# A change to a kernel

A Trainium2 kernel in raw Bass. Each change is traced through the code before it is run; then its result is given, and at the end why.

## The inputs

From the reference program:

~~~python
D_MODEL = 1024
BATCH = 1
SEQ = 256
DEPTH = 2
N_MIXERS = 2
PLE_DIM = 256
FFN_HIDDEN = ((8 * D_MODEL // 3 + 255) // 256) * 256
DA_HEADS = 8
DA_HEAD_DIM = D_MODEL // (2 * DA_HEADS)
Q_BLOCK = 128
NA_HEADS = 16
NA_HEAD_DIM = D_MODEL // NA_HEADS
GRID_W = 64
NA_KR = 8
NA_KC = 16
NORM_EPS = 1e-6
SUBLN_EPS = 1e-5
N_HEADS = 16
HEAD_DIM = D_MODEL // N_HEADS
HD = N_HEADS * HEAD_DIM
D_FF = ((8 * D_MODEL + 3 * 256 - 1) // (3 * 256)) * 256
BLOCK_Q = 128
N_A = DEPTH // 2
N_B = DEPTH - N_A
EPS = 1e-6
_drawn_inputs = setup_inputs
def setup_inputs(seed=0):
    out = dict(first_inputs(seed))
    for name, value in second_inputs(seed + 1).items():
        if name != "x":
            out[name + "_2"] = value
    return out
def setup_inputs(seed=0):
    import zlib
    import numpy as np
    out = dict(_drawn_inputs(seed))
    spreads = {}
    factors = {'norm_ple': 5.791,
     'da_lambda_k1': 8.0,
     'da_lambda_q2': 8.0,
     'na_b_qkv': 3.836,
     'attn_norm_g_2': 2.789,
     'shared_norm_g_2': 3.397,
     'shared_b_f_2': 5.372,
     'shared_k_norm_g_2': 8.0,
     'fox_q_norm_g_2': 8.0,
     'ple_norm_g_2': 8.0}
    for name, (base, spread) in spreads.items():
        noise = np.random.default_rng([zlib.crc32(name.encode()), seed]).standard_normal(out[name].shape)
        drawn = base * np.exp(spread * noise) if base else spread * noise
        out[name] = __import__('jax').numpy.asarray(drawn.astype(out[name].dtype))
    for name, factor in factors.items():
        out[name] = (out[name] * factor).astype(out[name].dtype)
    return out
~~~

## The kernel

This version passes the check below. Parts that the changes do not touch are left out, as marked.

~~~python
from contextlib import ExitStack
import math
import concourse.bass as bass
from concourse import mybir
F32 = mybir.dt.float32
F32R = mybir.dt.float32r
BF16 = mybir.dt.bfloat16
ALU = mybir.AluOpType
ACT = mybir.ActivationFunctionType
AX_X = mybir.AxisListType.X
P = 128
S = 256
T = S // P
D = 1024
KB = D // P
F = 2816
GC_COLS = 256
NG = F // GC_COLS
PD = 256
HG = 4
L_DA, L_NA, L_SB, L_FX = range(4)
LAYERS = 4
SCALE = 0.125
LAM_INIT = 0.8 - 0.6 * math.exp(-0.3 * 0)
MASKED = -1e30
RPB_ROW = 64
EPS = 1e-6
SUB_EPS = 1e-5
RING = 6
AHEAD = RING - 2
LO_AHEAD = AHEAD - 1
U_QKV = 0
QK_UNITS, V_UNITS = KB // 2, KB // 4
GROUP_UNITS = QK_UNITS + V_UNITS
U_WO = U_QKV + HG * GROUP_UNITS
SIDE_SLOT = U_WO + 6
U_GU0 = U_WO + KB
U_FFN = U_GU0 + 4
U_DOWN_LAST = U_FFN + 6 * (NG - 1)
U_PROJ = U_DOWN_LAST + 2
U_GATE = U_PROJ + 2
UNITS = U_GATE + KB
G_WO, G_DOWN, G_GATE, GROUPS = 4, 5, 6, 7
def count(labels):
    return {x: n + 1 for n, x in enumerate(labels)}
PE_STEPS = {
# ... lines 47 to 51 left out
ACT_STEPS = {
    L_DA: [["evacqk"], ["turnqk"], [], ["exp0"], ["exp1"], ["turnp0"], ["pv0", "turnp1"], ["pv1*"], ["turno*"]],
    L_NA: [["evacqk"], ["turnqk"], [], ["exp0"], ["exp1"], ["turnp0"], ["turnp1"], ["pvt*"]],
    L_SB: [["evacqk"], ["turnqk"], [], ["exp0"], ["exp1"], ["turnp0"], ["turnp1"], ["pvt*"]],
    L_FX: [["evacqk"], [], ["turnqk"], [], ["exp0", "exp1+"], ["turnp0"], ["turnp1"], ["pvt*"]],
}
DVE_STEPS = {
    L_DA: [[], ["turnqk"], ["evacv", "scores0"], ["scores1"], ["post0"], ["post1"], ["pv0", "turnp1"], ["pv1*"],
           ["turno*"]],
    L_NA: [["evacqk"], ["turnqk"], ["evacv", "scores0"], ["scores1"], ["post0"], ["turnp0", "post1"], ["turnp1"],
           ["pvt*"]],
    L_SB: [[], [], ["evacv", "scores0"], ["scores1"], ["post0"], ["post1", "turnp0"], ["turnp1"], ["pvt*"]],
    L_FX: [["evacqk"], ["headnorm"], ["evacv"], ["scores0"], ["scores1", "post0"], ["turnp0", "post1"], ["turnp1"],
           ["pvt*"]],
}
def steps(tables, L, s, behind=False):
    found = []
    for j in range(HG)[::-1]:
        r = s - GROUP_UNITS * j - QK_UNITS
        if L == L_FX and j == 0 and r > 0:
            r = r - 1 if r > 1 else -1
        if 0 <= r < len(tables[L]):
            for name in tables[L][r]:
                late = name.endswith("+") or name.endswith("*") and j < HG - 1
                if late == behind:
                    found.append((name.rstrip("+*"), j))
    return found
def keys(L, t):
    return P if L >= L_SB and t == 0 else S
def split_scores(L):
    return L < L_SB
def p_blocks(L, t):
    n = keys(L, t) // P
    if L == L_DA:
        return [(0, b, k) for b in range(2) for k in range(n)]
    return [(q, b, k) for q in range(2) for b in range(2) for k in range(n)]
FORGET = {2: "flog", 3: "flogB", 5: "flogT", 6: "fcum"}
def halves_at(r):
    return (2 * r, 2 * r + 1)
def turn_events():
    ev = []
    for L in range(LAYERS):
# ... lines 94 to 120 left out
EV_LIST = turn_events()
EV = {x: n for n, x in enumerate(EV_LIST)}
SPLIT = count([x for x in EV_LIST if x[0] in ("x", "o", "g", "side") or x[0] == "qk" and split_scores(x[1])])
NORMS = [(L, n) for L in range(2) for n in range(3)] + [(1, 3)] + [(L, n) for L in range(2, 4) for n in range(3)]
NORM = count(NORMS)
SUMS = {x: n for n, x in enumerate(NORMS)}
ATT = count([(L, j, t) for L in range(LAYERS) for j in range(HG) for t in range(T)])
SOFT = count([(L, j, t) for L in (L_DA, L_NA, L_FX) for j in range(HG) for t in range(T)])
GAIN_MIX, GAIN_FFN, GAIN_PLE = [0, 8, 48, 56], [16, 24, 64, 72], [32, 40, 80, 88]
GAIN_SHARED, GAIN_SUB, GAIN_K, GAIN_Q, GAIN_FINAL, GAIN_ROWS = 96, 104, 105, 106, 107, 115
def halves(q):
    return q // 2, q % 2
# ... lines 133 to 152 left out
def build(nc, a, out):
    ctx = ExitStack()
    with ctx:
        def sb(name, shape, dt=F32):
            return ctx.enter_context(nc.sbuf_tensor(name, shape, dt))
        def ps(name, shape):
            return ctx.enter_context(nc.psum_tensor(name, shape, F32))
        def sem(name):
            return ctx.enter_context(nc.semaphore(name))
# ... lines 162 to 175 left out
        qkv = sb("qkv", [P, 2, T, 768])
# ... lines 177 to 179 left out
        bias = sb("bias", [P, T, HG, 1024])
        o = sb("o", [P, T, 256])
        nab = sb("nab", [P, 2, 768])
        fin_gain = sb("fin_gain", [P, D])
        qk32 = fin_gain[:, :].rearrange("p (k c) -> p k c", k=4)
        ident = sb("ident", [P, P])
        gain_rows = sb("gain_rows", [P, P])
        gain = sb("gain", [P, GAIN_ROWS])
        junk = sb("junk", [P, D], BF16)
        ss = sb("ss", [P, len(NORMS), T])
        v2 = sb("v2", [P, T])
        rstd = sb("rstd", [P, len(NORMS), T])
        powm = sb("powm", [P, 8])
        mx = sb("mx", [P, T, 4])
        sums = sb("sums", [P, T, 4])
        rsum = sb("rsum", [P, T, 4])
        lamc = sb("lamc", [P, T, 2])
        ss_o = sb("ss_o", [P, T, 2])
        r_o = sb("r_o", [P, T, 2])
        ss_h = sb("ss_h", [P, T, 8])
        r_h = sb("r_h", [P, T, 8])
        lam_in = sb("lam_in", [P, 4, 64])
        lam = sb("lam", [P, 4])
        strict = sb("strict", [P, S])
        incl = sb("incl", [P, P])
# ... lines 205 to 218 left out
        rpb_dram = nc.dram_tensor("rpb_scratch", (120, 2, RPB_ROW), F32, kind="Internal").ap()
        nfc_dram = nc.dram_tensor("nfc_scratch", (16, S), F32, kind="Internal").ap()
        acc = [ps(f"acc{b}", [P, 512]) for b in range(4)]
# ... lines 222 to 226 left out
        bank_out = [sem(f"bank_out{b}") for b in range(4)]
# ... lines 228 to 239 left out
        scaled_ready = sem("scaled_ready")
        ss_ready, rstd_ready, fin_ready = sem("ss_ready"), sem("rstd_ready"), sem("fin_ready")
        scores_done, z_ready, mx_ready, e_ready = (sem("scores_done"), sem("z_ready"), sem("mx_ready"),
                                                   sem("e_ready"))
        p_ready = sem("p_ready")
        a_ready, sp_ready, arg_ready = sem("a_ready"), sem("sp_ready"), sem("arg_ready")
        so_ready, ro_ready = sem("so_ready"), sem("ro_ready")
        rpb_load, rpb_store = sem("rpb_load"), sem("rpb_store")
        bias_ready, rpb_in = sem("bias_ready"), sem("rpb_in")
        sq_ready, sh_ready, rh_ready, qk_ready = (sem("sq_ready"), sem("sh_ready"), sem("rh_ready"),
                                                  sem("qk_ready"))
        lam_dot, lam_exp = sem("lam_dot"), sem("lam_exp")
        wf_g, wf_hi, wf_ready = sem("wf_g"), sem("wf_hi"), sem("wf_ready")
        f_ready, f_sp, nfc_ready, nfc_store, nfc_load = (sem("f_ready"), sem("f_sp"), sem("nfc_ready"),
                                                         sem("nfc_store"), sem("nfc_load"))
        act_link, dve_link, pool_link = sem("act_link"), sem("dve_link"), sem("pool_link")
        out_stored = sem("out_stored")
        def acc_wait(eng, L, g, b, last):
            if g < HG:
                done, own = 2 * g + b // 2 + 1, b % 2 == 0
            else:
                done, own = 2 * HG + 3 * (g - HG) + b + 1, b < 3
            if own:
                eng.wait_ge(acc_done, (2 * HG + 3 * (GROUPS - HG)) * L + done)
            else:
                eng.wait_ge(unit_done, UNITS * L + last + 1)
        def wait_out(eng, e):
            eng.wait_ge(turn_out[e % 2], e // 2 + 1)
        def rs(L, n, t):
            i = NORM[(L, n)] - 1
            return rstd[:, i, t:t + 1]
# ... lines 271 to 273 left out
        def gate_up(L):
            if L < 2:
                return a["ffn_w_gate"][L], a["ffn_w_up"][L], 0
            return a["ffn_w_gu_2"][L - 2], a["ffn_w_gu_2"][L - 2], F
# ... lines 278 to 283 left out
        def _(sp):
            def load(u, parts, turns=0):
                if not isinstance(turns, int) or u >= RING:
                    sp.wait_ge(lo_done, turns * 6 + (u - RING + 1))
                for dst, src, n in parts:
                    sp.dma_start(dst, src).then_inc(weights_in[u % RING], 16 * n)
            def rows(w, kb, c0, c1):
                return w[kb * P:(kb + 1) * P, c0:c1]
            def load_misc():
# ... lines 293 to 306 left out
                for i, name in enumerate(("da_lambda_q1", "da_lambda_k1", "da_lambda_q2", "da_lambda_k2")):
                    sp.dma_start(lam_in[:, i, :], a[name].to_broadcast([P, 64])).then_inc(misc_in, 16)
                sp.dma_start(fin_gain[:, :], a["norm_final"].rearrange("(a p) -> a p", a=1).to_broadcast([P, D]))\
                    .then_inc(misc_in, 16)
# ... lines 311 to 314 left out
            def gu_parts(L, u, b, c0):
                gate, up, at = gate_up(L)
                dst = raw[:, u % RING, :].rearrange("p (k s c) -> p s k c", k=2, s=2)
                parts = []
                for sx, (w, off) in enumerate(((gate, 0), (up, at))):
                    src = w[2 * b * P:(2 * b + 2) * P, bass.ds(c0 + off, GC_COLS)]
                    parts.append((dst[:, sx], src.rearrange("(k p) c -> p k c", p=P), 1))
                return parts
# ... lines 323 to 352 left out
                def proj_parts(u, half):
                    dst = raw[:, u % RING, :].rearrange("p (k c) -> p k c", k=2)
                    return [(dst, proj_w[L][:, half * 512:half * 512 + 512].rearrange("(k p) c -> p k c", p=P), 2)]
# ... lines 356 to 364 left out
            for q in range(4):
                hf, t = halves(q)
                sp.wait_ge(bank_out[q], GROUPS * LAYERS)
                sp.dma_start(out[0, t * P:(t + 1) * P, hf * 512:hf * 512 + 512],
                             h[:, t, hf * 512:hf * 512 + 512]).then_inc(out_stored, 16)
            sp.wait_ge(out_stored, 64)
        @block.gpsimd
        def _(pool):
            links = [0]
            def link(ins):
                links[0] += 1
                ins.then_inc(pool_link, 1)
                pool.wait_ge(pool_link, links[0])
# ... lines 378 to 387 left out
            def alibi(j):
                for blk in range(2):
                    slope = 2.0 ** -(2 * j + blk + 1)
                    for t in range(T):
                        for par in range(2):
                            at = par * 512 + blk * 256
                            last = pool.tensor_scalar(bias[:, t, j, at:at + S], dist[:, t, :], -slope, 1.0 / SCALE,
                                                      ALU.mult, ALU.mult)
                last.then_inc(bias_ready, 1)
            def rms(dst, src, n, width, eps, ready):
                link(pool.tensor_scalar(dst, src, 1.0 / width, eps, ALU.mult, ALU.add))
                pool.tensor_tensor(dst, dst, powm[:, 0:n], ALU.pow).then_inc(ready, 1)
            def norm(L, n):
                i = NORM[(L, n)] - 1
                pool.wait_ge(ss_ready, 2 * (SUMS[(L, n)] + 1))
                if (L, n) == (2, 0):
                    rf = rstd[:, i - 1, :]
                    pool.wait_ge(rstd_ready, i)
                    link(pool.tensor_tensor(v2[:, :], rf, rf, ALU.mult))
                    link(pool.tensor_tensor(v2[:, :], v2[:, :], ss[:, i, :], ALU.mult))
                    link(pool.tensor_scalar(v2[:, :], v2[:, :], 1.0 / D, EPS, ALU.mult, ALU.add))
                    link(pool.tensor_tensor(v2[:, :], v2[:, :], powm[:, 0:2], ALU.pow))
                    pool.tensor_tensor(rstd[:, i, :], v2[:, :], rf, ALU.mult).then_inc(rstd_ready, 1)
                    return
                rms(rstd[:, i, :], ss[:, i, :], 2, D, EPS, rstd_ready)
            def load_side(L):
                if L:
                    pool.wait_ge(turned, EV[("side", L - 1)] + 1)
                pool.dma_start(side[:, :, :], side_x[L].rearrange("(t p) c -> p t c", p=P)).then_inc(side_in, 16)
            def head_rms(j):
                for t in range(T):
                    pool.wait_ge(sh_ready, 2 * j + t + 1)
                    rms(r_h[:, t, :], ss_h[:, t, :], 8, 64, EPS, rh_ready)
            def forget_load(j):
                pool.dma_start(bias[:, 1, j, :], nfc_dram[4 * j:4 * j + 4, :].rearrange("h (a c) -> a (h c)", a=1)
                               .to_broadcast([P, 4 * S])).then_inc(nfc_load, 16)
            def forget_bias(j):
                pool.wait_ge(nfc_load, 16 * (j + 1))
                src = bias[:, 1, j, :].rearrange("p (x c) -> p x c", c=S)
                dst = bias[:, 0, j, :].rearrange("p (x c) -> p x c", c=S)
                m = incl[:, :].unsqueeze(1).to_broadcast([P, 4, P])
                pool.tensor_tensor(dst[:, :, 0:P], src[:, :, 0:P], m, ALU.add)
                pool.tensor_tensor(src[:, :, P:S], src[:, :, P:S], m, ALU.add).then_inc(bias_ready, 1)
            def load_nab(j):
                src = a["na_b_qkv"].rearrange("a (s c) -> a s c", s=3)[:, :, j * 256:j * 256 + 256]
                pool.dma_start(nab[:, j % 2, :].rearrange("p (s c) -> p s c", s=3),
                               src.to_broadcast([P, 3, 256])).then_inc(nab_in[j % 2], 16)
            def later_tables():
                link(pool.memset(strict[:, :], 0.0))
                link(pool.affine_select(out=strict[:, P:S], in_=strict[:, P:S], compare_op=ALU.is_gt, fill=MASKED,
                                        base=0, pattern=[[-1, P]], channel_multiplier=1))
                link(pool.memset(incl[:, :], 0.0))
# ... lines 440 to 455 left out
            def rpb_gather(t, r2, j):
                for par in range(2):
                    src = bass.AP(tensor=rpb_dram.tensor,
                                  offset=((4 * j + par) * 15 + 7 - 2 * t - r2) * RPB_ROW + 15 - 63,
                                  ap=[[1, 64], [2 * 15 * RPB_ROW, 2], [1, 256]])
                    dst = bias[64 * r2:64 * r2 + 64, t, j, par * 512:par * 512 + 512]
                    pool.dma_start(dst.rearrange("p (x c) -> p x c", x=2), src).then_inc(rpb_in, 16)
            def rpb_window(t, j):
                for par in range(2):
                    b = bias[:, t, j, par * 512:par * 512 + 512].rearrange("p (r c) -> p r c", c=64)
                    last = pool.tensor_tensor(b, b, window[:, ::-1].unsqueeze(1).to_broadcast([P, 8, 64]), ALU.add)
                return last
            alibi(0)
            for L in range(LAYERS):
                if L == L_NA:
                    load_nab(0)
                    load_nab(1)
                norm(L, 0)
                load_side(L)
                if L == L_DA:
                    alibi(1)
                if L == L_FX:
                    pool.wait_ge(nfc_ready, 1)
                    pool.dma_start(nfc_dram[:, :], nfcT).then_inc(nfc_store, 16)
                    head_rms(0)
                    pool.wait_ge(nfc_store, 16)
                    forget_load(0)
                for s in range(U_GU0):
                    if L == L_NA and s < U_WO and s % GROUP_UNITS == 0:
                        j = s // GROUP_UNITS
                        if j >= 2:
                            pool.wait_ge(bank_out[3], GROUPS * L + j - 1)
                            load_nab(j)
                    for name, j in steps(PE_STEPS, L, s) + steps(PE_STEPS, L, s, True):
                        if L == L_FX and name == "evacqk":
                            if j:
                                head_rms(j)
                            for n in ([0, 1] if j == 0 else [j + 1] if j + 1 < HG else []):
                                forget_bias(n)
                                if n + 1 < HG:
                                    forget_load(n + 1)
                        if L == L_DA and name in ("pv0", "pv1"):
                            t = int(name[-1])
                            pool.wait_ge(so_ready, 2 * j + t + 1)
                            rms(r_o[:, t, :], ss_o[:, t, :], 2, 128, SUB_EPS, ro_ready)
                            if t == 1 and j == 0:
                                alibi(2)
                                later_tables()
                            if t == 1 and j == 1:
                                alibi(3)
                norm(L, 1)
                if L == L_DA:
                    pool.wait_ge(rpb_store, 16)
                    pool.wait_ge(z_ready, ATT[(L_DA, HG - 1, T - 1)])
                    pieces = [(t, j) for t in range(T) for j in range(HG)]
                    for n, (t, j) in enumerate(pieces):
# ... lines 512 to 515 left out
                        last = rpb_window(t, j)
                    last.then_inc(bias_ready, T)
                norm(L, 2)
                if L == 1:
                    norm(1, 3)
        @block.scalar
        def _(act):
            links = [0]
            def link(ins):
                links[0] += 1
                ins.then_inc(act_link, 1)
                act.wait_ge(act_link, links[0])
# ... lines 528 to 535 left out
            def split(u, parts, turns=0):
                act.wait_ge(weights_in[u % RING], turns * 32 + 32 * (u // RING + 1))
                if not isinstance(turns, int) or u >= RING:
                    act.wait_ge(unit_done, turns * 6 + (u - RING + 1))
                for c0, c1, g in parts:
                    scale = 1.0 if g is None else gain[:, g:g + 1]
                    ins = act.activation(whi[:, u % RING, c0:c1], raw[:, u % RING, c0:c1], ACT.Copy, scale=scale)
                ins.then_inc(hi_done, 1)
            def split_ahead(L, s):
                u = UNITS * L + s + AHEAD
                if u < LAYERS * UNITS:
                    split(u, unit_parts(u // UNITS, u % UNITS))
            def norm(L, n):
                i, done = NORM[(L, n)] - 1, 2 * SUMS[(L, n)]
                for t in range(T):
                    if done + t:
                        act.wait_ge(ss_ready, done + t)
                    if (L, n) == (2, 0):
                        act.wait_ge(scaled_ready, t + 1)
                    act.activation(junk[:, :], (aT if (L, n) == (2, 0) else h)[:, t, :], ACT.Square,
                                   accum_out=ss[:, i, t:t + 1]).then_inc(ss_ready, 1)
            def turn_x(L, n, quarters):
                for q in quarters:
                    hf, t = halves(q)
                    e = EV[("x", L, n, q)]
                    act.wait_ge(turned, e + 1)
                    act.activation(xhi[:, 4 * hf:4 * hf + 4, t * P:(t + 1) * P],
                                   tb[e % 2][:, :].rearrange("p (k c) -> p k c", k=4), ACT.Copy).then_inc(turn_hi, 1)
            def attention(L, name, j):
                t = int(name[-1]) if name[-1] in "01" else 0
                B = j % 2
                kk = keys(L, t)
                zt = z[:, t, :].rearrange("p (x c) -> p x c", c=S)[:, :, 0:kk]
                if name == "evacqk":
                    if L == L_NA:
                        return
                    act.wait_ge(rstd_ready, NORM[(L, 0)])
                    for t in range(T):
                        acc_wait(act, L, j, t, GROUP_UNITS * j + QK_UNITS - 1)
                        act.activation(qkv[:, B, t, 0:512], acc[t][:, :], ACT.Copy, scale=rs(L, 0, t))\
                            .then_inc(bank_out[t], 1)
                    if L == L_FX:
                        for t in range(T):
                            act.wait_ge(bank_out[t], GROUPS * L + j + 1)
                            act.activation(nab[:, t, 0:512], qkv[:, B, t, 0:512], ACT.Square).then_inc(sq_ready, 1)
                elif name == "turnqk":
                    if L == 2 and j == 0:
                        act.wait_ge(fin_ready, T)
                    for t in range(T):
                        e = EV[("qk", L, j, t)]
                        act.wait_ge(turned, e + 1)
                        src = tb[e % 2][:, :].rearrange("p (k c) -> p k c", k=4)
                        dst = qkT[:, :, t * P:(t + 1) * P]
                        if split_scores(L):
                            act.activation(dst, src, ACT.Copy).then_inc(turn_hi, 1)
                            continue
                        dst = qk32[:, :, t * P:(t + 1) * P]
# ... lines 593 to 636 left out
            def hidden_sig(L, t, bank):
                act.activation(aT[:, 0, t * 256:t * 256 + 256], bank[:, 0:256], ACT.Sigmoid, scale=rs(L, 1, t))\
                    .then_inc(sig_done, 1)
# ... lines 640 to 643 left out
            for L in range(LAYERS):
                base = UNITS * L
                for s in range(U_FFN):
# ... lines 647 to 658 left out
                    if L == 2 and s == 1:
                        act.wait_ge(bank_out[2], GROUPS * L)
                        act.wait_ge(bank_out[3], GROUPS * L)
                        norm(1, 3)
                    if s in (1, U_GU0 + 1):
# ... lines 664 to 742 left out
        def _(dve):
            links = [0]
            def link(ins):
                links[0] += 1
                ins.then_inc(dve_link, 1)
                dve.wait_ge(dve_link, links[0])
            def split(u, parts, turns=0):
                dve.wait_ge(hi_done, turns * 6 + (u + 1))
                for c0, c1, g in parts:
                    w, hi, lo = (x[:, u % RING, c0:c1] for x in (raw, whi, wlo))
                    if g is None:
                        ins = dve.tensor_tensor(lo, w, hi.bitcast(F32), ALU.subtract)
                    else:
                        ins = dve.scalar_tensor_tensor(out=lo, in0=w, scalar=gain[:, g:g + 1],
                                                       in1=hi.bitcast(F32), op0=ALU.mult, op1=ALU.subtract)
                ins.then_inc(lo_done, 1)
            def split_ahead(L, s):
                u = UNITS * L + s + LO_AHEAD
                if u < LAYERS * UNITS:
                    split(u, unit_parts(u // UNITS, u % UNITS))
            def lo_half(label, lo, hi, src, e, turns=0, per=0):
                dve.wait_ge(turn_hi, turns * per + SPLIT[label])
                dve.tensor_tensor(lo, src, hi.bitcast(F32), ALU.subtract).then_inc(turn_out[e % 2], 1)
            def turn_x(L, n, quarters):
                for q in quarters:
                    hf, t = halves(q)
                    e = EV[("x", L, n, q)]
                    at = (slice(None), slice(4 * hf, 4 * hf + 4), slice(t * P, (t + 1) * P))
                    lo_half(("x", L, n, q), xlo[at], xhi[at],
                            tb[e % 2][:, :].rearrange("p (k c) -> p k c", k=4), e)
            def add_to_h(L, g, last, quarters):
                for q in quarters:
                    hf, t = halves(q)
                    acc_wait(dve, L, g, q, last)
                    hq = h[:, t, hf * 512:hf * 512 + 512]
                    dve.tensor_tensor(hq, acc[q][:, :], hq, ALU.add).then_inc(bank_out[q], 1)
            def gated_side(L, quarters):
                for q in quarters:
                    hf, t = halves(q)
                    c = slice(hf * 512, hf * 512 + 512)
                    dve.wait_ge(gate_sig, 4 * L + q + 1)
                    dve.wait_ge(proj_out, 4 * L + q + 1)
                    dve.tensor_tensor(aT[:, t, c], aT[:, t, c], z[:, t, c], ALU.mult).then_inc(gated, 1)
                    dve.wait_ge(gated, 4 * L + q + 1)
                    dve.tensor_tensor(h[:, t, c], h[:, t, c], aT[:, t, c], ALU.add).then_inc(bank_out[q], 1)
            def final_scaled():
                for q in range(4):
                    dve.wait_ge(bank_out[q], GROUPS * 2)
                for t in range(T):
                    dve.tensor_tensor(aT[:, t, :], h[:, t, :], fin_gain[:, :], ALU.mult).then_inc(scaled_ready, 1)
            def final_norm():
                dve.wait_ge(rstd_ready, NORM[(1, 3)])
                dve.wait_ge(turned, EV[("x", 2, 0, 3)] + 1)
                for t in range(T):
                    dve.scalar_tensor_tensor(out=h[:, t, :], in0=h[:, t, :], scalar=rs(1, 3, t),
                                             in1=fin_gain[:, :], op0=ALU.mult, op1=ALU.mult).then_inc(fin_ready, 1)
            def scores(L, j, t):
                kk = keys(L, t)
                zt = z[:, t, :].rearrange("p (x c) -> p x c", c=S)[:, :, 0:kk]
                src = sc[:, :, :].rearrange("p q (b c) -> p (q b) c", c=S)[:, :, 0:kk]
                if L == L_DA:
                    dve.wait_ge(bias_ready, j + 1)
                elif L in (L_NA, L_SB):
                    dve.wait_ge(bias_ready, HG + T)
                elif L == L_FX:
                    dve.wait_ge(bias_ready, HG + T + j + 1)
                dve.wait_ge(scores_done, ATT[(L, j, t)])
                if L == L_SB:
                    m = strict[:, S - kk:S] if t == 0 else strict[:, :]
                    dve.scalar_tensor_tensor(out=zt, in0=src, scalar=SCALE, in1=m.unsqueeze(1).to_broadcast([P, 4, kk]),
                                             op0=ALU.mult, op1=ALU.add).then_inc(z_ready, 1)
                    return
                for x in range(4):
                    add, to, prod = bias[:, t, j, x * S:x * S + kk], zt[:, x, :], src[:, x, :]
                    if L == L_NA:
                        add, to, prod = (y.rearrange("p (r c) -> p r c", c=64) for y in (add, to, prod))
                        add = add[:, :, ::-1]
                    ins = dve.tensor_tensor_reduce(out=to, in0=prod, in1=add, scale=-SCALE, scalar=3e38, op0=ALU.add,
                                                   op1=ALU.min, accum_out=mx[:, t, x:x + 1])
                ins.then_inc(z_ready, 1)
                if L == L_FX:
                    dve.wait_ge(z_ready, ATT[(L, j, t)])
                    fq = nfc[:, t, 4 * j:4 * j + 4]
                    link(dve.tensor_tensor(mx[:, t, :], mx[:, t, :], fq, ALU.add))
                    dve.tensor_tensor(mx[:, t, :], mx[:, t, :], fq, ALU.subtract).then_inc(mx_ready, 1)
# ... lines 828 to 850 left out
                    ins.then_inc(a_ready, 1)
                    return
                zt = z[:, t, :].rearrange("p (x c) -> p x c", c=S)[:, :, 0:kk]
                dve.tensor_tensor(zt, zt, rsum[:, t, :].unsqueeze(2).to_broadcast([P, 4, kk]), ALU.mult)\
                    .then_inc(p_ready, 1)
            def attention(L, name, j):
                t = int(name[-1]) if name[-1] in "01" else 0
                B = j % 2
                if name in ("evacqk", "evacv"):
                    dve.wait_ge(rstd_ready, NORM[(L, 0)])
                    half, c0, c1 = (0, 0, 512) if name == "evacqk" else (1, 512, 768)
                    if L == L_NA:
                        dve.wait_ge(nab_in[B], 16 * (j // 2 + 1))
                        for t in range(T):
                            b = 2 * half + t
                            acc_wait(dve, L, j, b, GROUP_UNITS * j + (GROUP_UNITS if half else QK_UNITS) - 1)
                            dve.scalar_tensor_tensor(out=qkv[:, B, t, c0:c1], in0=acc[b][:, 0:c1 - c0],
                                                     scalar=rs(L, 0, t), in1=nab[:, B, c0:c1], op0=ALU.mult,
                                                     op1=ALU.add).then_inc(bank_out[b], 1)
                    elif half:
                        for t in range(T):
                            acc_wait(dve, L, j, 2 + t, GROUP_UNITS * (j + 1) - 1)
                            dve.tensor_scalar(qkv[:, B, t, c0:c1], acc[2 + t][:, 0:256], rs(L, 0, t), None,
                                              ALU.mult).then_inc(bank_out[2 + t], 1)
                    if L == L_FX and not half:
                        for t in range(T):
                            dve.wait_ge(sq_ready, 2 * j + t + 1)
                            dve.tensor_reduce(ss_h[:, t, :], nab[:, t, 0:512].rearrange("p (x c) -> p x c", c=64),
                                              AX_X, ALU.add).then_inc(sh_ready, 1)
                elif name == "turnqk":
                    for t in range(T):
                        e, at = EV[("qk", L, j, t)], (slice(None), slice(None), slice(t * P, (t + 1) * P))
                        lo_half(("qk", L, j, t), qklo[at], qkT[at],
                                tb[e % 2][:, :].rearrange("p (k c) -> p k c", k=4), e)
                elif name == "headnorm":
                        for t in range(T):
                            dve.wait_ge(rh_ready, 2 * j + t + 1)
                            x = qkv[:, B, t, 0:512].rearrange("p (x c) -> p x c", c=64)
                            dve.tensor_tensor(x, x, r_h[:, t, :].unsqueeze(2).to_broadcast([P, 8, 64]), ALU.mult)\
                                .then_inc(qk_ready, 1)
                elif name == "scores0":
                    scores(L, j, 0)
                elif name == "scores1":
                    scores(L, j, 1)
                elif name.startswith("post"):
                    after_exp(L, j, t)
                elif name.startswith("turnp"):
                    if ("p", L, j, t, 1) in EV:
                        e = EV[("p", L, j, t, 1)]
# ... lines 900 to 912 left out
            def hidden(L, banks, wait_base, turns=0, per=0):
                for t in range(T):
                    sg = aT[:, 0, t * 256:t * 256 + 256]
                    dve.wait_ge(sig_done, turns * per + (wait_base + t + 1))
                    dve.scalar_tensor_tensor(out=sg, in0=banks[t][:, 256:512], scalar=rs(L, 1, t), in1=sg,
                                             op0=ALU.mult, op1=ALU.mult).then_inc(gmid, 1)
                for t in range(T):
                    sg = aT[:, 0, t * 256:t * 256 + 256]
                    dve.wait_ge(gmid, turns * per + (wait_base + t + 1))
                    dve.scalar_tensor_tensor(out=aT[:, 1, t * 256:t * 256 + 256], in0=banks[t][:, 0:256],
                                             scalar=rs(L, 1, t), in1=sg, op0=ALU.mult, op1=ALU.mult)\
                        .then_inc(gu_out, 1)
# ... lines 925 to 933 left out
            for L in range(LAYERS):
                base = UNITS * L
                for s in range(U_FFN):
# ... lines 937 to 958 left out
                    if L == L_FX and s == 3:
                        e = EV[("flogB", L)]
                        dve.wait_ge(rstd_ready, NORM[(L, 0)])
                        dve.wait_ge(turned, e + 1)
                        bp = bf[:, :].rearrange("p (j b q) -> p q j b", q=2, b=2)
# ... lines 964 to 1072 left out
        def _(pe):
            def use(e, turns=0):
                if e >= 2:
                    pe.wait_ge(turn_out[e % 2], turns + e // 2)
            def ready(u, turns=0):
                pe.wait_ge(lo_done, turns * 6 + (u + 1))
            def three(dst, xh, xl, wh, wl, first, last):
                pe.matmul(dst, xh, wh, start=first, stop=False)
                pe.matmul(dst, xh, wl, start=False, stop=False)
                return pe.matmul(dst, xl, wh, start=False, stop=last)
# ... lines 1083 to 1109 left out
            def x_wait(L, n, s, first, t):
                if s in (first, first + 2):
                    wait_out(pe, EV[("x", L, n, (2 if s > first else 0) + t)])
            def first_pair(L, n, s, behind):
                wait_out(pe, EV[("x", L, n, 0)])
                for t in range(T):
                    if t:
                        wait_out(pe, EV[("x", L, n, t)])
                    if GROUPS * L and n == 0:
                        pe.wait_ge(bank_out[t], GROUPS * L)
                    for b in range(2):
                        u = UNITS * L + s + b
# ... lines 1122 to 1131 left out
            def qkv_unit(L, s):
# ... lines 1133 to 1137 left out
                for t in range(T):
                    bank = 2 * half + t
                    x_wait(L, 0, s, 0, t)
                    if first and GROUPS * L + j:
                        pe.wait_ge(bank_out[bank], GROUPS * L + j)
                    for k in range(blocks):
                        ins = three(acc[bank][:, 0:w], xhi[:, at + k, t * P:(t + 1) * P],
# ... lines 1145 to 1149 left out
            def gu_unit(L, s, b, turns=0):
                u = UNITS * L + s
                ready(u, turns)
                for t in range(T):
                    dst = acc[t][:, :] if s < U_FFN else sc[:, t, :]
                    x_wait(L, 1, s, U_GU0, t)
                    if b == 0 and s >= U_FFN:
                        if isinstance(turns, int) and turns == 0:
                            pe.wait_ge(z_ready, ATT[(L, HG - 1, T - 1)])
                        else:
                            pe.wait_ge(gu_out, turns * 2 + (2 * NG * L + t + 1))
# ... lines 1161 to 1183 left out
            def turn(e, blocks, width=P):
                for n, src in enumerate(blocks):
                    rows, cols = src.shape[0], src.shape[1]
                    ins = pe.transpose(tb[e % 2][0:cols, n * rows:(n + 1) * rows], src, ident[0:rows, 0:rows])
                ins.then_inc(turned, 1)
            def turn_x(L, n, quarters, h_ready):
                for q in quarters:
                    hf, t = halves(q)
                    e = EV[("x", L, n, q)]
                    use(e)
                    h_ready(q)
                    turn(e, [h[:, t, (4 * hf + k) * P:(4 * hf + k + 1) * P] for k in range(4)])
            def attention(L, name, j):
                t = int(name[-1]) if name[-1] in "01" else 0
                B = j % 2
                if name == "turnqk":
                    for t in range(T):
                        e = EV[("qk", L, j, t)]
                        use(e)
                        if L == L_FX:
                            pe.wait_ge(qk_ready, 2 * j + t + 1)
                        else:
                            pe.wait_ge(bank_out[t], GROUPS * L + j + 1)
                        turn(e, [qkv[:, B, t, k * P:(k + 1) * P] for k in range(4)])
                elif name.startswith("scores"):
                    for tt in range(T):
                        wait_out(pe, EV[("qk", L, j, tt)])
                    n = ATT[(L, j, t)] - 1
                    if n:
                        pe.wait_ge(z_ready, n)
                    if L and j == 0 and t == 0:
                        pe.wait_ge(proj_out, 4 * L)
# ... lines 1216 to 1227 left out
                elif name.startswith("turnp"):
# ... lines 1229 to 1232 left out
                    else:
                        pe.wait_ge(p_ready, SOFT[(L, j, t)] - SOFT[(L_DA, HG - 1, T - 1)])
                    blocks = p_blocks(L, t)
                    for n in range(len(blocks) // 4):
# ... lines 1237 to 1240 left out
                elif name in ("pv0", "pv1"):
# ... lines 1242 to 1244 left out
                    for kt in range(T):
                        pe.wait_ge(bank_out[2 + kt], GROUPS * L + j + 1)
                    for n, (q, b, k) in enumerate(p_blocks(L, t)):
                        c = b * P
# ... lines 1249 to 1251 left out
                elif name == "pvt":
# ... lines 1253 to 1257 left out
                    for kt in range(T):
                        pe.wait_ge(bank_out[2 + kt], GROUPS * L + j + 1)
                    for b in range(2):
                        for k in range(T):
# ... lines 1262 to 1274 left out
            def turn_g(L, g, wait, turns=0):
                for t in range(T):
                    e = EV[("g", L, g, t)]
                    use(e, turns)
                    pe.wait_ge(gu_out, turns * 2 + (wait + t + 1))
                    turn(e, [aT[:, 1, t * 256 + k * P:t * 256 + (k + 1) * P] for k in range(2)])
            def down_unit(L, s, b, g, first, last, turns=0):
                gh, gl = (ohi, olo) if last is not None else (ghi, glo)
                if b == 0:
                    for t in range(T):
                        e = EV[("g", L, g, t)]
                        pe.wait_ge(turn_out[e % 2], turns + (e // 2 + 1))
                wide_unit(L, s, b, gh, gl, first, bool(last), G_DOWN, turns)
# ... lines 1288 to 1291 left out
                def h_start(q, L=L):
                    if L == 0:
                        pe.wait_ge(x_in[q], 16)
                    else:
                        pe.wait_ge(bank_out[q], GROUPS * L)
                def h_ffn(q):
                    pe.wait_ge(bank_out[q], GROUPS * L + G_WO + 1)
                def behind_wo(b, k):
                    if (b, k) in ((2, 0), (3, 0)):
                        turn_x(L, 1, [b - 2], h_ffn)
                def behind_gate(b, k):
                    if L + 1 < LAYERS and (b, k) in ((2, 1), (3, 1)):
                        turn_x(L + 1, 0, [b - 2], lambda q: h_start(q, L + 1))
# ... lines 1305 to 1357 left out
                def ffn_body(i, first=False, last=False):
                    for b in range(4):
                        if b == 1:
                            turn_g(L, 0, 2 * NG * L, i)
                        gu_unit(L, U_FFN + b, b, i)
                    for b in range(2):
                        if last and b == 1:
                            turn_g(L, NG - 1, 2 * NG * L + 2 * (NG - 1))
                        down_unit(L, U_FFN + 4 + b, b, 0, first and b == 0, None, i)
# ... lines 1367 to 1381 left out
_INS = ['x', 'p', 'norm_mix', 'norm_ffn', 'norm_ple', 'norm_final', 'da_w_qkv', 'da_w_o', 'da_lambda_q1',
# ... lines 1383 to 1387 left out
def kernel(**inputs):
# ... lines 1389 to 1394 left out
    for name in _INS:
        x = _np.ascontiguousarray(inputs[name])
        arrays[f"in_{name}"] = x
        args[name] = nc.dram_tensor(f"in_{name}", x.shape, _mybir.dt.from_np(x.dtype), kind="ExternalInput").ap()
    out = nc.dram_tensor("out", (1, S, D), _mybir.dt.float32, kind="ExternalOutput").ap()
# ... lines 1400 to 1403 left out
~~~

## The check

Each version is built for the chip and then run in the instruction-level simulator with its race detector on. The run must end, and the outputs must be finite and agree with the reference within bounds. A version can fail by a data race, a semaphore race, a deadlock, NaN or inf, wrong values, a read of memory that it has not written, or a refusal by the build. The simulator fills memory that was never written with NaN and refuses most reads of bytes that still belong to an earlier tile.

## Change 1, to the kernel above

~~~diff
--- before.py
+++ after.py
@@ -61,7 +61,7 @@
     L_NA: [["evacqk"], ["turnqk"], ["evacv", "scores0"], ["scores1"], ["post0"], ["turnp0", "post1"], ["turnp1"],
            ["pvt*"]],
     L_SB: [[], [], ["evacv", "scores0"], ["scores1"], ["post0"], ["post1", "turnp0"], ["turnp1"], ["pvt*"]],
-    L_FX: [["evacqk"], ["headnorm"], ["evacv"], ["scores0"], ["scores1", "post0"], ["turnp0", "post1"], ["turnp1"],
+    L_FX: [["evacqk", "headnorm"], [], ["evacv"], ["mask", "scores0"], ["scores1", "post0"], ["turnp0", "post1"], ["turnp1"],
            ["pvt*"]],
 }
 def steps(tables, L, s, behind=False):
@@ -189,7 +189,8 @@
         ss = sb("ss", [P, len(NORMS), T])
         v2 = sb("v2", [P, T])
         rstd = sb("rstd", [P, len(NORMS), T])
-        powm = sb("powm", [P, 8])
+        powm = sb("powm", [P, 16])
+        eps_h = sb("eps_h", [P, T])
         mx = sb("mx", [P, T, 4])
         sums = sb("sums", [P, T, 4])
         rsum = sb("rsum", [P, T, 4])
@@ -246,12 +247,11 @@
         so_ready, ro_ready = sem("so_ready"), sem("ro_ready")
         rpb_load, rpb_store = sem("rpb_load"), sem("rpb_store")
         bias_ready, rpb_in = sem("bias_ready"), sem("rpb_in")
-        sq_ready, sh_ready, rh_ready, qk_ready = (sem("sq_ready"), sem("sh_ready"), sem("rh_ready"),
-                                                  sem("qk_ready"))
+        sq_ready, sh_ready, rh_ready = sem("sq_ready"), sem("sh_ready"), sem("rh_ready")
         lam_dot, lam_exp = sem("lam_dot"), sem("lam_exp")
         wf_g, wf_hi, wf_ready = sem("wf_g"), sem("wf_hi"), sem("wf_ready")
         f_ready, f_sp, nfc_ready, nfc_store, nfc_load = (sem("f_ready"), sem("f_sp"), sem("nfc_ready"),
-                                                         sem("nfc_store"), sem("nfc_load"))
+                                                         sem("nfc_store"), [sem(f"nfc_load{j}") for j in range(HG)])
         act_link, dve_link, pool_link = sem("act_link"), sem("dve_link"), sem("pool_link")
         out_stored = sem("out_stored")
         def acc_wait(eng, L, g, b, last):
@@ -415,19 +415,18 @@
                     pool.wait_ge(turned, EV[("side", L - 1)] + 1)
                 pool.dma_start(side[:, :, :], side_x[L].rearrange("(t p) c -> p t c", p=P)).then_inc(side_in, 16)
             def head_rms(j):
+                if j == 0:
+                    link(pool.tensor_scalar(eps_h[:, :], ss[:, NORM[(L_FX, 0)] - 1, :], EPS / D, EPS * EPS,
+                                            ALU.mult, ALU.add))
                 for t in range(T):
                     pool.wait_ge(sh_ready, 2 * j + t + 1)
-                    rms(r_h[:, t, :], ss_h[:, t, :], 8, 64, EPS, rh_ready)
+                    link(pool.tensor_scalar(r_h[:, t, :], ss_h[:, t, :], 1.0 / 64, eps_h[:, t:t + 1], ALU.mult,
+                                            ALU.add))
+                r = r_h[:, :, :].rearrange("p t x -> p (t x)")
+                pool.tensor_tensor(r, r, powm[:, 0:16], ALU.pow).then_inc(rh_ready, 1)
             def forget_load(j):
                 pool.dma_start(bias[:, 1, j, :], nfc_dram[4 * j:4 * j + 4, :].rearrange("h (a c) -> a (h c)", a=1)
-                               .to_broadcast([P, 4 * S])).then_inc(nfc_load, 16)
-            def forget_bias(j):
-                pool.wait_ge(nfc_load, 16 * (j + 1))
-                src = bias[:, 1, j, :].rearrange("p (x c) -> p x c", c=S)
-                dst = bias[:, 0, j, :].rearrange("p (x c) -> p x c", c=S)
-                m = incl[:, :].unsqueeze(1).to_broadcast([P, 4, P])
-                pool.tensor_tensor(dst[:, :, 0:P], src[:, :, 0:P], m, ALU.add)
-                pool.tensor_tensor(src[:, :, P:S], src[:, :, P:S], m, ALU.add).then_inc(bias_ready, 1)
+                               .to_broadcast([P, 4 * S])).then_inc(nfc_load[j], 16)
             def load_nab(j):
                 src = a["na_b_qkv"].rearrange("a (s c) -> a s c", s=3)[:, :, j * 256:j * 256 + 256]
                 pool.dma_start(nab[:, j % 2, :].rearrange("p (s c) -> p s c", s=3),
@@ -475,9 +474,9 @@
                 if L == L_DA:
                     alibi(1)
                 if L == L_FX:
+                    head_rms(0)
                     pool.wait_ge(nfc_ready, 1)
                     pool.dma_start(nfc_dram[:, :], nfcT).then_inc(nfc_store, 16)
-                    head_rms(0)
                     pool.wait_ge(nfc_store, 16)
                     forget_load(0)
                 for s in range(U_GU0):
@@ -490,10 +489,8 @@
                         if L == L_FX and name == "evacqk":
                             if j:
                                 head_rms(j)
-                            for n in ([0, 1] if j == 0 else [j + 1] if j + 1 < HG else []):
-                                forget_bias(n)
-                                if n + 1 < HG:
-                                    forget_load(n + 1)
+                            if j + 1 < HG:
+                                forget_load(j + 1)
                         if L == L_DA and name in ("pv0", "pv1"):
                             t = int(name[-1])
                             pool.wait_ge(so_ready, 2 * j + t + 1)
@@ -569,15 +566,16 @@
                 if name == "evacqk":
                     if L == L_NA:
                         return
+                    if L == L_FX:
+                        for t in range(T):
+                            acc_wait(act, L, j, t, GROUP_UNITS * j + QK_UNITS - 1)
+                            act.activation(nab[:, t, 0:512], acc[t][:, :], ACT.Square).then_inc(sq_ready, 1)
+                        return
                     act.wait_ge(rstd_ready, NORM[(L, 0)])
                     for t in range(T):
                         acc_wait(act, L, j, t, GROUP_UNITS * j + QK_UNITS - 1)
                         act.activation(qkv[:, B, t, 0:512], acc[t][:, :], ACT.Copy, scale=rs(L, 0, t))\
                             .then_inc(bank_out[t], 1)
-                    if L == L_FX:
-                        for t in range(T):
-                            act.wait_ge(bank_out[t], GROUPS * L + j + 1)
-                            act.activation(nab[:, t, 0:512], qkv[:, B, t, 0:512], ACT.Square).then_inc(sq_ready, 1)
                 elif name == "turnqk":
                     if L == 2 and j == 0:
                         act.wait_ge(fin_ready, T)
@@ -857,7 +855,8 @@
                 t = int(name[-1]) if name[-1] in "01" else 0
                 B = j % 2
                 if name in ("evacqk", "evacv"):
-                    dve.wait_ge(rstd_ready, NORM[(L, 0)])
+                    if L != L_FX or name == "evacv":
+                        dve.wait_ge(rstd_ready, NORM[(L, 0)])
                     half, c0, c1 = (0, 0, 512) if name == "evacqk" else (1, 512, 768)
                     if L == L_NA:
                         dve.wait_ge(nab_in[B], 16 * (j // 2 + 1))
@@ -883,11 +882,19 @@
                         lo_half(("qk", L, j, t), qklo[at], qkT[at],
                                 tb[e % 2][:, :].rearrange("p (k c) -> p k c", k=4), e)
                 elif name == "headnorm":
-                        for t in range(T):
-                            dve.wait_ge(rh_ready, 2 * j + t + 1)
-                            x = qkv[:, B, t, 0:512].rearrange("p (x c) -> p x c", c=64)
-                            dve.tensor_tensor(x, x, r_h[:, t, :].unsqueeze(2).to_broadcast([P, 8, 64]), ALU.mult)\
-                                .then_inc(qk_ready, 1)
+                    dve.wait_ge(rh_ready, j + 1)
+                    for t in range(T):
+                        dve.tensor_tensor(qkv[:, B, t, 0:512].rearrange("p (x c) -> p x c", c=64),
+                                          acc[t][:, :].rearrange("p (x c) -> p x c", c=64),
+                                          r_h[:, t, :].unsqueeze(2).to_broadcast([P, 8, 64]), ALU.mult)\
+                            .then_inc(bank_out[t], 1)
+                elif name == "mask":
+                    dve.wait_ge(nfc_load[j], 16)
+                    src = bias[:, 1, j, :].rearrange("p (x c) -> p x c", c=S)
+                    dst = bias[:, 0, j, :].rearrange("p (x c) -> p x c", c=S)
+                    m = incl[:, :].unsqueeze(1).to_broadcast([P, 4, P])
+                    dve.tensor_tensor(dst[:, :, 0:P], src[:, :, 0:P], m, ALU.add)
+                    dve.tensor_tensor(src[:, :, P:S], src[:, :, P:S], m, ALU.add).then_inc(bias_ready, 1)
                 elif name == "scores0":
                     scores(L, j, 0)
                 elif name == "scores1":
@@ -1200,10 +1207,7 @@
                     for t in range(T):
                         e = EV[("qk", L, j, t)]
                         use(e)
-                        if L == L_FX:
-                            pe.wait_ge(qk_ready, 2 * j + t + 1)
-                        else:
-                            pe.wait_ge(bank_out[t], GROUPS * L + j + 1)
+                        pe.wait_ge(bank_out[t], GROUPS * L + j + 1)
                         turn(e, [qkv[:, B, t, k * P:(k + 1) * P] for k in range(4)])
                 elif name.startswith("scores"):
                     for tt in range(T):
~~~

### Trace

1. Hunks, in the diff's order.
- DVE_STEPS[L_FX]: `headnorm` moves into index 0 after `evacqk`, index 1 becomes empty, and `mask` precedes `scores0` at index 3.
- `powm` grows from 8 to 16 columns, and `eps_h` [P, 2] is new.
- Semaphores: `qk_ready` is removed, and `nfc_load` becomes a list of four.
- Pool `head_rms`: computes `eps_h`, then `r_h` for both t, then one `pow` over 16 columns. `rh_ready` rises once per j.
- Pool `forget_bias` is removed, and `forget_load` uses `nfc_load[j]`.
- Pool L_FX prologue: `head_rms(0)` now precedes the `nfc_ready` wait. In the s loop only `forget_load(j + 1)` remains.
- ACT `evacqk` for L_FX: squares `acc[t]` into `nab` and returns, with no `qkv` write, no `bank_out` and no rstd wait.
- DVE `evacqk` for L_FX drops the rstd wait. `headnorm` reads `acc[t]`, writes `qkv` and increments `bank_out[t]`. `mask` takes over the additions.
- PE `turnqk` waits on `bank_out[t]` in every layer.

2. Arithmetic. The old form had x = acc·r, scaled by (mean(x²)+EPS)^-0.5. Dividing r out gives acc·(mean(acc²)+EPS/r²)^-0.5. With r = (ss/D+EPS)^-0.5, EPS/r² = ss·EPS/D + EPS². The code has `EPS / D, EPS * EPS` with mult then add, which matches. Is `ss` the right row? `NORM[(L_FX, 0)] - 1` is the index `norm(3,0)` uses, and only (2,0) takes a special route. The V columns still use `rs(L, 0, t)`, and `evacv` keeps its rstd wait. The values agree up to rounding.

3. Are the new operands written before they are read? `eps_h` follows `norm(L, 0)` on Pool, which waits `ss_ready`. The write is under `link`, so the next op sees it. Each `r_h[:, t, :]` write is linked before `pow`. `powm[:, 0:16]` needs columns 8 to 15 filled. Its initialisation is in a left-out part, so nothing is concluded from it.

4. Legality. `headnorm` has one PSUM input (`acc[t]`) and SBUF `r_h`, and the output is SBUF fp32. The Trainium skill's PSUM page allows VectorE one tensor input from PSUM. GpSimd touches only `ss`, `eps_h`, `r_h`, `powm`, all SBUF. The pointer scalar `eps_h[:, t:t + 1]` is [P, 1] fp32. Shapes: `acc[t]` is [P, 512], viewed as 8×64, against `r_h` broadcast to [P, 8, 64]. `r_h` merged is 2×8 = 16, equal to `powm[:, 0:16]`.

5. Can ACT and DVE, or PE, collide on banks 0 and 1? The squares wait through `acc_wait`. `sq_ready` 2j+t+1 lets DVE reduce, `sh_ready` lets Pool compute, and `rh_ready` j+1 comes after both t. Only then does `headnorm` read `acc[0]` and `acc[1]`, so both squares are complete. PE's first unit of group j+1 waits `bank_out[bank]` at GROUPS·L+j+1, which is now `headnorm`'s own increment. For j = 0 that is 22, the same number ACT used to produce. One increment per bank per group remains, so later counts are unchanged.

6. Reused buffers, j = 1.
- `nab[:, t]`: the ACT square of j = 1 needs `acc_done` of group 1, whose matmuls needed `bank_out` from `headnorm` 0, which needed `rh_ready` 1, hence both reductions. Ordered.
- `ss_h`: the same chain goes through Pool's linked reads. Ordered.
- `r_h`: Pool's write waits `sh_ready`, past `headnorm` 0 for that t by the `bank_out` chain. The last case, j = 3, is the same.
- `qkv[:, B]` at j = 2 overwrites what PE transposed for j = 0. The acc signal of group 2 comes from later PE matmuls, and the tensor engine page says matmuls start and complete in program order. Ordered.

7. Can the earlier `headnorm` deadlock? For j = 0, r = 0 gives s = 4. DVE reduces, then waits `rh_ready` 1. Pool reaches `head_rms(0)` after `norm(3,0)` and `load_side(3)`, before the `nfc_ready` wait. That matters, since `flogT` comes at s = 5. The moved call closes that cycle. Of the weight units, PE needs only units 0 to 3, whose low halves DVE made at s ≤ 0 (LO_AHEAD = 3).

8. For j = 1, s = 10: the reversed j loop puts `evacqk, headnorm` of group 1 before `turnp0, post1` of group 0. DVE already had to wait there for `sq_ready`, so the only addition is Pool's answer. Pool has passed `nfc_ready` (s = 5) and `nfc_store`, and its s loop for L_FX waits on nothing but `sh_ready`. Pool's trigger is `evacqk` in PE_STEPS, whose table is left out, but it only orders Pool's list. For j = 3 (s = 22) the reasoning is the same. No cycle.

9. `mask`. `forget_load` runs for 0, then 1, 2, 3 at `evacqk` of j = 0, 1, 2, so every load is issued. Two loads may now be in flight at once. Could a wait be met by the wrong DMA? Each has its own semaphore at 16, as the DMA page asks. Each writes a separate `bias[:, 1, j]`.

10. Is `incl` visible to DVE? Pool built it in `later_tables` (partly left out), then issued the load after many linked operations. DVE waits that load's semaphore, so the order carries over.

11. Do `scores` see the masked bias? `bias_ready` stands at 4+2 = 6 before L_FX. `mask` 0 makes it 7, and `scores(3, 0, 0)` waits HG+T+0+1 = 7. The first addition carries no increment, and the VectorE page warns that a same-engine read-after-write needs a semaphore or one intervening op. Here the second addition stands between and its completion is awaited; the queue is strict FIFO. For t = 0, keys is 128, so only `dst[:, :, 0:P]` is read, exactly what was written. For t = 1, 0:P is unmasked and P:S masked, as before. `"mask"` ends in k, so the t parse gives 0.

12. Waits that went with removed blocks. ACT no longer waits rstd in `evacqk`, but its square uses no rstd. PE's `qk_ready` wait is replaced by `bank_out[t]`, whose increment is attached to the `qkv` write itself. `rh_ready` once per group matches `j + 1`.

13. Weighing. Nothing printed fails. The riskiest new access is `headnorm`'s direct read of `acc[t]`, with PE's next group behind it. It is closed by `dve.wait_ge(rh_ready, j + 1)` in front and `.then_inc(bank_out[t], 1)` after. The residue is the unseen initialisation of `powm`. The forecast is a pass.

Verdict before the run: it passes the check (chance of passing: 87 in 100).

### Result

The version passed the check.

## Why change 1 passed

A near version failed with a semaphore race:

~~~text
SemaphoreRace: DVE (I-4497) waits for semaphore $168 nfc_load >= 16, which can be met by Pool (I-1094) (incremented it to 16) and also by Pool (I-1095) (incremented it to 32): on hardware the wait may pass after either.
~~~

From that version to this one:

~~~diff
--- before.py
+++ after.py
@@ -252,5 +252,5 @@
         wf_g, wf_hi, wf_ready = sem("wf_g"), sem("wf_hi"), sem("wf_ready")
         f_ready, f_sp, nfc_ready, nfc_store, nfc_load = (sem("f_ready"), sem("f_sp"), sem("nfc_ready"),
-                                                         sem("nfc_store"), sem("nfc_load"))
+                                                         sem("nfc_store"), [sem(f"nfc_load{j}") for j in range(HG)])
         act_link, dve_link, pool_link = sem("act_link"), sem("dve_link"), sem("pool_link")
         out_stored = sem("out_stored")
@@ -427,5 +427,5 @@
             def forget_load(j):
                 pool.dma_start(bias[:, 1, j, :], nfc_dram[4 * j:4 * j + 4, :].rearrange("h (a c) -> a (h c)", a=1)
-                               .to_broadcast([P, 4 * S])).then_inc(nfc_load, 16)
+                               .to_broadcast([P, 4 * S])).then_inc(nfc_load[j], 16)
             def load_nab(j):
                 src = a["na_b_qkv"].rearrange("a (s c) -> a s c", s=3)[:, :, j * 256:j * 256 + 256]
@@ -890,5 +890,5 @@
                             .then_inc(bank_out[t], 1)
                 elif name == "mask":
-                    dve.wait_ge(nfc_load, 16 * (j + 1))
+                    dve.wait_ge(nfc_load[j], 16)
                     src = bias[:, 1, j, :].rearrange("p (x c) -> p x c", c=S)
                     dst = bias[:, 0, j, :].rearrange("p (x c) -> p x c", c=S)
~~~

The easiest place to break was the wait for the forget-bias load. Before the change Pool held its own wait: `forget_bias(n)` began with `pool.wait_ge(nfc_load, 16 * (j + 1))`, and `forget_load(n + 1)` came after it, so one load was in flight at a time. The change moves the wait to DVE's `mask`. Pool now issues `forget_load(0)`, and at group 0's `evacqk` issues `forget_load(1)` with no wait on load 0 between them.

The near version kept one `nfc_load` and had DVE wait `16 * (j + 1)`. Its message shows the result: DVE I-4497 waits for 16, and Pool I-1094 (to 16) or I-1095 (to 32) can meet it. I-1094 and I-1095 are likely loads 0 and 1. The passing version differs only in `[sem(f"nfc_load{j}") for j in range(HG)]`, `.then_inc(nfc_load[j], 16)` and `dve.wait_ge(nfc_load[j], 16)`, so one DMA alone can meet each wait.

The rule comes from the message, and the Trainium skill's DMA page agrees: a semaphore per in-flight slot, since another DMA's engine increments can fill the count early. Stale bias from the near version on a chip was not run.

`headnorm`'s PSUM read is ordered too: `rh_ready` follows both squares, and `bank_out[t]` releases the bank.

The trace in hindsight. The forecast was right. Step 9 decided it: two loads in flight, one semaphore each.

False words:
- Step 1, "only `forget_load(j + 1)` remains": in the s loop `head_rms(j)` also stays, for j above 0.
- Step 4, "GpSimd touches only `ss`, `eps_h`, `r_h`, `powm`": `head_rms` also reads `ss_h`, likewise SBUF.
- Step 6, "needs `acc_done` of group 1": true for t = 0; for t = 1 `acc_wait` takes `unit_done`.
- Step 8, "waits on nothing but `sh_ready`": `link` also waits `pool_link`.

None changes the outcome. Step 13 ranked the `acc[t]` read riskiest; the near run failed at step 9's wait.

Step 3 left `powm` open; the finite pass settles its columns 8 to 15 in the simulator. Steps 7 and 8 used s = 5 for `nfc_ready`, whose increment is left out, and step 10 leaned on the partly left-out `later_tables`.

To carry over. When a wait on DMA completion moves from the issuing engine to a consumer, check whether the issuer can now start the next DMA before the first lands; if so, a shared counted semaphore no longer tells which DMA finished.
